# Three-layer transformer forward: gated convolution, sparse attention, mLSTM, FFNs

A Trainium2 kernel in Tile, and a series of changes to it. Each change is traced through the code, then its result is given.

The kernel carries 256 tokens as two row blocks `x[b]` of 128 partitions through `mixer_a`, `ffn(0)`, `nsa`, `ffn(1)`, `mixer_b` and `ffn(2)`. Most weights stream through `raw` slots, are split into high and low `F32R` parts by ScalarE and VectorE, and `mm3` accumulates three matmuls per tile in PSUM. The two attention mixers and the mLSTM run as software pipelines: `pipeline` calls each stage for item `i - lag` at step `i`, and hooks insert other work at fixed steps. Between `ffn` tiles, `ada` builds the modulation columns `mod` and the gates `gt`. All tiles come from tagged pools with fixed slot counts, and Tile derives the semaphores and slot waits from the reads and writes that the code makes.

## The inputs

The reference program's inputs, by name, type and shape:

~~~text
x: float32 [1, 256, 1024]
a_norm: float32 [1, 1024]
a_w_in: float32 [1, 1024, 3072]
a_conv: float32 [1, 3, 1024]
a_w_out: float32 [1, 1024, 1024]
kv_norm: float32 [1024]
w_kv: float32 [1024, 1536]
cmp_pe_k: float32 [32, 64]
cmp_w1_k: float32 [2048, 256]
cmp_w2_k: float32 [256, 64]
cmp_pe_v: float32 [32, 64]
cmp_w1_v: float32 [2048, 256]
cmp_w2_v: float32 [256, 64]
b_norm: float32 [1, 1024]
b_w_qg: float32 [1, 1024, 1072]
b_w_o: float32 [1, 1024, 1024]
f_norm: float32 [2, 1024]
f_w_gu: float32 [2, 1024, 5632]
f_w_down: float32 [2, 2816, 1024]
final_norm: float32 [1024]
c_2: float32 [1, 1024]
g_mix_2: float32 [1, 1024]
w_in_2: float32 [1, 1024, 3592]
w_conv_2: float32 [1, 4, 1024]
b_conv_2: float32 [1, 1024]
b_igate_2: float32 [1, 4]
b_fgate_2: float32 [1, 4]
q_norm_g_2: float32 [1, 64]
k_norm_g_2: float32 [1, 64]
mlstm_norm_g_2: float32 [1, 512]
w_out_2: float32 [1, 1024, 1024]
g_ffn_2: float32 [1, 1024]
w_gate_2: float32 [1, 1024, 2816]
w_up_2: float32 [1, 1024, 2816]
w_down_2: float32 [1, 2816, 1024]
w_ada_2: float32 [1, 1024, 6144]
b_ada_2: float32 [1, 6144]
~~~

## The kernel

This version passes the check below. Parts that the changes do not touch are left out, as marked.

~~~python
import math
from contextlib import ExitStack
import numpy as np
import concourse.bass as bass
import concourse.tile as tile
from concourse import mybir
from concourse._compat import with_exitstack
F32 = mybir.dt.float32
F32R = mybir.dt.float32r
AF = mybir.ActivationFunctionType
OP = mybir.AluOpType
AX = mybir.AxisListType
T, D, F = 256, 1024, 2816
NJ = F // 256
NEG = -1.0e30
SLOPES = [2.0 ** (-8.0 * (h + 1) / 16.0) for h in range(16)]
CFG = dict(raw=5, hl=10, xt=4, s4=6, s2=14, s1=8, mm=2, acc=4, tp=2, cmph=1, q01=2, q21=4, lag1=2, lag2=4,
           ada0=5, adas=1, mch=(6, 7, 3, 4, 5), ach=(0, 1, 2), mlag=(0, 1, 3), alag=(0, 2, 3), dnx=0, mpos=0,
           pab=(6, 3, 7), kvp=1, qp=1)
def _pieces():
    p = [("a_in", c, h) for c in (2, 4, 3, 5, 0, 1) for h in range(2)]
    p += [("a_out", c, h) for c in range(2) for h in range(2)]
    for j in range(NJ):
        p += [("gu0", j, h) for h in range(2)] + [("dn0", j, 0)]
    p += [("kv", c, h) for c in range(3) for h in range(2)]
    p += [("w1k", 0, h) for h in range(2)] + [("w1v", 0, h) for h in range(2)]
    p += [("qg", c, h) for c in range(3) for h in range(2)]
    p += [("wo", c, h) for c in range(2) for h in range(2)]
    for j in range(NJ):
        p += [("gu1", j, h) for h in range(2)] + [("dn1", j, 0)]
    p += [("ada", c, h) for c in range(12) for h in range(2)]
    p += [("w_in", c, h) for c in range(8) for h in range(2)]
    p += [("w_out", c, h) for c in range(2) for h in range(2)]
    for j in range(NJ):
        p += [("gu2", j, h) for h in range(2)] + [("dn2", j, 0)]
    return {k: i for i, k in enumerate(p)}
PIECES = _pieces()
WIDTH = {("qg", 1): 304, ("qg", 2): 256, ("w_in", 6): 264, ("w_in", 7): 256}
Q_ORDER = [4 * (2 * (c // 4) + s) + c % 4 for c in range(8) for s in range(2)]
_COLS = [("a_norm", 8), ("f_norm0", 8), ("kv_norm", 8), ("b_norm", 8), ("f_norm1", 8), ("g_mix", 8),
         ("g_ffn", 8), ("a_conv", 24), ("w_conv", 32), ("b_conv", 8), ("mlstm_g", 4), ("q_g", 1),
         ("k_g", 1), ("cT", 8), ("pe_k", 16), ("pe_v", 16), ("b_if", 8)]
COL = {}
# ... lines 44 to 47 left out
NCOL = _o
_TABS = [("ident", 128), ("ones", 128), ("R", 256), ("lnc", 256), ("mask", 256), ("triu", 256),
         ("Rc", 32), ("slope", 16), ("qscale", 8)]
TAB = {}
# ... lines 52 to 55 left out
NTAB = _o
def _tables():
    t = np.zeros((128, NTAB), np.float32)
    q = np.arange(128)[:, None]
    k = np.arange(256)[None, :]
    t[:, TAB["ident"]] = np.eye(128)
    t[:, TAB["ones"]] = 1.0
    dist = q + 128 - k
# ... lines 64 to 74 left out
    t[:, TAB["slope"]] = np.array([SLOPES[h] for h in Q_ORDER])[None, :]
    for cc in range(8):
        for s in range(2):
            t[s * 64:(s + 1) * 64, TAB["qscale"].start + cc] = 0.125 / SLOPES[Q_ORDER[2 * cc + s]]
    return t
class Net:
    def __init__(self, ctx, tc, wall, cols, tabs, w2, rows, x, out, stop=99, cfg=None):
        self.tc, self.nc = tc, tc.nc
        self.wall, self.rows, self.xin, self.out, self.stop = wall, rows, x, out, stop
        cfg = dict(CFG, **(cfg or {}))
        nc = self.nc
        e = ctx.enter_context
        self.cn = e(tc.tile_pool(name="cn", bufs=1))
        self.wp = e(tc.tile_pool(name="wp", bufs=1))
        self.ac = e(tc.tile_pool(name="ac", bufs=1))
        self.ps = e(tc.tile_pool(name="ps", bufs=1, space=bass.MemoryType.PSUM))
        self.cfg = cfg
        self.cache, self.rawc = {}, {}
        self.x = [self.cn.tile([128, D], F32, name=f"x{b}") for b in range(2)]
        self.ident = self.cn.tile([128, 128], F32, name="ident")
        nc.scalar.dma_start(self.ident, tabs[:, :128])
        self.cols = self.cn.tile([128, NCOL], F32, name="cols")
        nc.scalar.dma_start(self.cols, cols)
        for b in range(2):
            for h in range(2):
                nc.sync.dma_start(self.x[b][:, h * 512:(h + 1) * 512],
                                  x[b * 128:(b + 1) * 128, h * 512:(h + 1) * 512])
            if b == 0:
                self.raw(("a_in", 2, 0), 0)
                self.raw(("a_in", 2, 0), 1)
        self.tabs = self.cn.tile([128, NTAB - 128], F32, name="tabs")
        self.tabs_in = tabs
        self.w2_in = w2
        self.mhalf = self.cn.tile([128, 8], F32, name="mhalf")
        nc.gpsimd.memset(self.mhalf, -0.5)
    def tab(self, n):
        s = TAB[n]
        return self.tabs[:, s.start - 128:s.stop - 128]
    def col(self, n, i=None, m=1):
        s = COL[n]
        return self.cols[:, s] if i is None else self.cols[:, s.start + i:s.start + i + m]
    def s4(self, name, shape=None, dt=F32):
        return self.ac.tile([128, 1056] if shape is None else shape, dt, name=name, tag="s4", bufs=self.cfg["s4"])
    def s2(self, name, shape=None, dt=F32):
        return self.ac.tile([128, 512] if shape is None else shape, dt, name=name, tag="s2", bufs=self.cfg["s2"])
    def s1(self, name, shape=None, dt=F32):
        return self.ac.tile([128, 256] if shape is None else shape, dt, name=name, tag="s1", bufs=self.cfg["s1"])
    def sm(self, name, w, bufs=4):
        return self.ac.tile([128, w], F32, name=name, tag=f"sm_{name}", bufs=bufs)
    def xt(self, name):
        return self.ac.tile([128, 8, 128], F32R, name=name, tag="xt", bufs=self.cfg["xt"])
    def pm(self, shape=None):
        return self.ps.tile(shape or [128, 512], F32, name="pm", tag="pm", bufs=self.cfg["mm"])
    def pa(self, shape=None):
        return self.ps.tile(shape or [128, 512], F32, name="pa", tag="pa", bufs=self.cfg["acc"])
    def pt(self, shape=None):
        return self.ps.tile(shape or [128, 4, 128], F32, name="pt", tag="pt", bufs=self.cfg["tp"])
    def raw(self, key, sub):
        k = key + (sub,)
        if k not in self.rawc:
            n = 2 * WIDTH.get(key[:2], 512)
            t = self.wp.tile([128, n], F32, name="raw", tag="raw", bufs=self.cfg["raw"])
            self.nc.sync.dma_start(t, self.wall[PIECES[key]][:, sub * n:(sub + 1) * n])
            self.rawc[k] = t
        return self.rawc[k]
    def split(self, hi, lo, src):
        return self.nc.scalar.copy(hi, src), self.nc.vector.tensor_sub(lo, src, hi.bitcast(F32))
    def w(self, key, sub):
        k = key + (sub,)
        if k not in self.cache:
            n = 2 * WIDTH.get(key[:2], 512)
            r = self.raw(key, sub)
            if key[0] in ("dn0", "dn1") and 2 * NJ - 4 <= 2 * key[1] + sub < 2 * NJ - 4 + self.cfg["dnx"]:
                hi, lo = self.s4("hi4", [128, n], F32R), self.s4("lo4", [128, n], F32R)
            else:
                hi = self.wp.tile([128, n], F32R, name="hi", tag="hi", bufs=self.cfg["hl"])
                lo = self.wp.tile([128, n], F32R, name="lo", tag="lo", bufs=self.cfg["hl"])
            gain = {"kv": "kv_norm", "qg": "b_norm"}.get(key[0])
            if gain is None:
                self.split(hi, lo, r)
            else:
                for i in range(2):
                    s = slice(i * n // 2, (i + 1) * n // 2)
                    g = self.col(gain, 4 * key[2] + 2 * sub + i)
                    self.nc.scalar.activation(hi[:, s], r[:, s], AF.Copy, scale=g)
                    self.nc.vector.scalar_tensor_tensor(lo[:, s], r[:, s], g, hi[:, s].bitcast(F32), op0=OP.mult,
# ... lines 161 to 163 left out
    def mm3(self, ps, xh, xl, wh, wl, start, stop):
        mm = self.nc.tensor.matmul
        mm(ps, xh, wh, start=start, stop=False)
        mm(ps, xh, wl, start=False, stop=False)
        mm(ps, xl, wh, start=False, stop=stop)
    def proj(self, ps, x, wname, c, kts=range(8), ends=(0, 7)):
        xh, xl = x
        n = WIDTH.get((wname, c), 512)
        for kt in kts:
            hi, lo = self.w((wname, c, kt // 4), (kt % 4) // 2)
            o = (kt % 2) * n
            self.mm3(ps, xh[:, kt, :], xl[:, kt, :], hi[:, o:o + n], lo[:, o:o + n], kt == ends[0], kt == ends[1])
    def pipeline(self, items, stages, lags, hooks={}):
        for i in range(len(items) + lags[-1]):
            if i in hooks:
                hooks[i]()
            for f, lag in zip(stages, lags):
                if 0 <= i - lag < len(items):
                    f(*items[i - lag])
    def rstd_of(self, parts, eps):
        nc = self.nc
        t = self.sm("ms", 1)
        nc.vector.tensor_scalar(t, parts[:, 0:1], parts[:, 1:2], eps, op0=OP.add, op1=OP.add)
        r = self.sm("rstd", 1, bufs=8)
        nc.gpsimd.tensor_tensor(r, t, self.mhalf[:, 0:1], op=OP.pow)
        return r
    def squares(self, b, parts, h):
        j = self.s2("sqj")
        self.nc.scalar.activation(j, self.x[b][:, h * 512:(h + 1) * 512], AF.Square, scale=1.0 / 32.0,
                                  accum_out=parts[:, h:h + 1])
    def transposed(self, src4, evac):
        p = self.pt()
        for i, s in enumerate(src4):
            self.nc.tensor.transpose(p[:, i, :], s, self.ident)
        return evac(p)
    def xT_half(self, b, h, dst, gain=None, src=None, affine=None):
        nc = self.nc
        src = self.x[b] if src is None else src
        p = self.pt()
        for i in range(4):
            k = h * 4 + i
            o = (i if src is not self.x[b] else k) * 128
            nc.tensor.transpose(p[:, i, :], src[:, o:o + 128], self.ident)
        hl = [d[:, h * 4:h * 4 + 4, :] for d in dst]
        if gain is None and affine is None:
            return self.split(*hl, p)
        t = self.s2("xg", [128, 4, 128])
        if affine is None:
            nc.vector.tensor_mul(t, p, gain[:, h * 4:h * 4 + 4].unsqueeze(2).to_broadcast([128, 4, 128]))
        else:
            for i in range(4):
                k = h * 4 + i
                if i % 2:
                    nc.scalar.activation(t[:, i, :], p[:, i, :], AF.Identity, scale=affine[0][:, k:k + 1],
                                         bias=affine[1][:, k:k + 1])
                else:
                    nc.vector.tensor_scalar(t[:, i, :], p[:, i, :], affine[0][:, k:k + 1], affine[1][:, k:k + 1],
                                            op0=OP.mult, op1=OP.add)
        return self.split(*hl, t)
    def norm(self, gain, eps, post=None):
        X, R, parts = {}, {}, {}
        def after(b, h, bank):
            if h == 0:
                X[b] = self.xt("xh"), self.xt("xl")
                parts[b] = self.sm("parts", 2)
            xs = self.x[b][:, h * 512:(h + 1) * 512]
            if bank is not None:
                self.nc.vector.tensor_add(xs, xs, bank)
            self.xT_half(b, h, X[b], gain)
            self.squares(b, parts[b], h)
            if h == 1:
                r = self.rstd_of(parts[b], eps)
                R[b] = post(r) if post else r
        return after, X, R
    def norm_mod(self, aff, eps, gate=None, fin=None):
        nc = self.nc
        X, parts, later = {}, {}, []
        def after(b, h, bank):
            if h == 0:
                parts[b] = self.sm("parts4", 4)
            hs = slice(h * 512, (h + 1) * 512)
            xs = self.x[b][:, hs]
            if gate is None:
                nc.vector.tensor_add(xs, xs, bank)
            else:
                t = self.s2("gy")
                nc.vector.tensor_mul(t, bank, gate[:, hs])
                nc.vector.tensor_add(xs, xs, t)
            self.squares(b, parts[b][:, :2], h)
            if fin is not None:
                nc.vector.tensor_mul(xs, xs, fin[h])
                self.squares(b, parts[b][:, 2:], h)
            if h == 0:
                return
            if fin is None:
                rr = self.rstd_of(parts[b], eps)
            else:
                t, u = self.sm("ms", 1), self.sm("ms", 1)
                nc.vector.tensor_scalar(t, parts[b][:, 0:1], parts[b][:, 1:2], eps, op0=OP.add, op1=OP.add)
                nc.vector.scalar_tensor_tensor(u, t, 1.0e-6, parts[b][:, 2:3], op0=OP.mult, op1=OP.add)
                nc.vector.tensor_add(u, u, parts[b][:, 3:4])
                rr, r = self.sm("rstd", 1, bufs=8), self.sm("rstd", 1, bufs=8)
                nc.gpsimd.tensor_tensor(rr, u, self.mhalf[:, 0:1], op=OP.pow)
                nc.gpsimd.tensor_tensor(r, t, self.mhalf[:, 0:1], op=OP.pow)
            X[b] = self.xt("xh"), self.xt("xl")
            for k in range(2):
                ks = slice(k * 512, (k + 1) * 512)
                xn = self.s2("xn")
                nc.vector.tensor_scalar(xn, self.x[b][:, ks], rr, None, op0=OP.mult)
                self.marks = self.xT_half(b, k, X[b], src=xn, affine=aff)
            if fin is not None:
                later.append((b, r))
        def finish():
            for b, r in later:
                nc.vector.tensor_scalar(self.x[b], self.x[b], r, None, op0=OP.mult)
        return after, X, finish
    def ffn(self, layer, x, rs, after, between=None):
        nc = self.nc
        acc = [[self.pa() for _ in range(2)] for _ in range(2)]
        hts = {}
        def gu(b, j):
            p = self.pm()
            self.proj(p, x[b], f"gu{layer}", j)
            sg, h = self.s1("sg"), self.s1("hh")
            if rs is None:
                nc.scalar.activation(sg, p[:, :256], AF.Silu)
                nc.vector.tensor_mul(h, sg, p[:, 256:])
            else:
                nc.scalar.activation(sg, p[:, :256], AF.Silu, scale=rs[b])
                nc.vector.scalar_tensor_tensor(h, sg, rs[b], p[:, 256:], op0=OP.mult, op1=OP.mult)
            q = self.pt([128, 2, 128])
            for i in range(2):
                nc.tensor.transpose(q[:, i, :], h[:, i * 128:(i + 1) * 128], self.ident)
            hh, hl = self.s1("hth", [128, 2, 128], F32R), self.s1("htl", [128, 2, 128], F32R)
            self.split(hh, hl, q)
            hts[b, j] = (hh, hl)
        def dn(b, j):
            hh, hl = hts.pop((b, j))
            last = j == NJ - 1
            for n, i in ((0, 0), (0, 1), (1, 0), (1, 1)) if last else ((0, 0), (1, 0), (0, 1), (1, 1)):
                hi, lo = self.w((f"dn{layer}", j, 0), i)
                self.mm3(acc[b][n], hh[:, i, :], hl[:, i, :], hi[:, n * 512:(n + 1) * 512],
                         lo[:, n * 512:(n + 1) * 512], j == 0 and i == 0, last and i == 1)
                if last and i == 1:
                    after(b, n, acc[b][n])
        for j in range(NJ):
            gu(0, j)
            if j:
                dn(0, j - 1)
            if j == NJ - 1:
                dn(0, j)
            gu(1, j)
            if j:
                dn(1, j - 1)
            if between:
                between(j)
        dn(1, NJ - 1)
    def mixer_a(self, after):
        nc = self.nc
        def post(r):
            r2 = self.sm("r2", 1)
            nc.vector.tensor_mul(r2, r, r)
            return r, r2
# ... lines 327 to 335 left out
        Y = [(self.xt("yh"), self.xt("yl")) for b in range(2)]
# ... lines 337 to 347 left out
        for c in (2, 4, 3, 5, 0, 1):
            for b in range(2):
# ... lines 350 to 352 left out
                if c in (2, 3):
                    t = self.s2("csb")
                    nc.scalar.activation(t, p, AF.Copy, scale=RS[b][1])
                    csb[b] = t
                elif c in (4, 5):
                    cv = self.s2("cv")
                    nc.vector.tensor_mul(cv, p, csb[b])
                    q = self.pt()
                    for i in range(4):
                        nc.tensor.transpose(q[:, i, :], cv[:, i * 128:(i + 1) * 128], self.ident)
                    nc.scalar.copy(cvT[h][:, :, 2 + 128 * b:130 + 128 * b], q)
                    conv(b, h)
                else:
                    t = self.s2("bsb")
                    nc.scalar.activation(t, p, AF.Copy, scale=RS[b][0])
                    q = self.pt()
                    for i in range(4):
                        nc.tensor.transpose(q[:, i, :], t[:, i * 128:(i + 1) * 128], self.ident)
                    y = self.s2("y", [128, 4, 128])
                    nc.vector.tensor_mul(y, q, us[b, h])
                    self.split(Y[b][0][:, h * 4:h * 4 + 4, :], Y[b][1][:, h * 4:h * 4 + 4, :], y)
        self.outproj(Y, "a_out", after)
    def outproj(self, Y, name, after):
        for c in range(2):
            for b in range(2):
                p = self.pa()
                self.proj(p, Y[b], name, c)
                after(b, c, p)
    def nsa(self, X, R, after):
        nc, cf = self.nc, self.cfg
        tp, cp = nc.tensor.transpose, nc.scalar.copy
        XD = [self.s4("xd", [128, 4, 240]) for _ in range(2)]
        KT = self.s4("kT", [128, 2, 2, 256])
        V = [self.s2("v", [128, 2, 256]) for _ in range(2)]
        QT = {}
        w2 = self.s2("w2", [128, 2, 2, 128])
        nc.scalar.dma_start(w2, self.w2_in)
        for c in range(3):
            for b in range(2):
                p = self.pm() if b or not cf["kvp"] else self.pa()
                self.proj(p, X[b], "kv", c)
                if c == 0:
                    for s in range(2):
                        t = self.s2("dup", [128, 4, 2, 64])
                        nc.scalar.activation(t, p[:, s * 256:(s + 1) * 256].rearrange("p (g d) -> p g d", g=4)
                                             .unsqueeze(2).to_broadcast([128, 4, 2, 64]), AF.Copy, scale=R[b])
                        q = self.pt()
                        for g in range(4):
                            tp(q[:, g, :], t[:, g].rearrange("p a d -> p (a d)"), self.ident)
                        pe = self.col("pe_k" if s == 0 else "pe_v")
                        for half in range(2):
                            hs = slice(half * 64, half * 64 + 64)
                            lo = max(0, 128 * b - 16 * half)
                            hi = min(240, 128 * b + 128 - 16 * half)
                            o = lo - (128 * b - 16 * half)
                            m = (hi - lo) // 16
# ... lines 409 to 412 left out
                else:
# ... lines 414 to 416 left out
                    nc.vector.tensor_scalar(V[b][:, i, :], p[:, 256:], R[b], None, op0=OP.mult)
                    q = self.pt([128, 2, 128])
                    for g in range(2):
                        tp(q[:, g, :], t[:, g * 128:(g + 1) * 128], self.ident)
                    cp(KT[:, :, i, b * 128:(b + 1) * 128], q)
        KC = self.sm("kc", 64, bufs=1)
        VC = self.s2("vc", [128, 2, 2, 128])
        nc.gpsimd.memset(KC, 0.0)
        nc.gpsimd.memset(VC, 0.0)
        def compress(s):
# ... lines 427 to 442 left out
            if s == 0:
                kp = self.pm([128, 60])
                for hh in range(2):
                    nc.tensor.matmul(kp, w2[:, 0, hh, :], h3[:, hh, :], start=hh == 0, stop=hh == 1)
                for k in range(2):
                    ks = slice(k * 64, (k + 1) * 64)
                    nc.vector.tensor_copy(KC[ks].rearrange("p (a s n) -> p a s n", a=2, s=2)[:, :, k, :15],
                                          kp[ks].rearrange("p (a s n) -> p a s n", a=2, s=2)[:, :, k])
            else:
                vr = self.s2("vr", [128, 2, 2, 2, 2, 32])
                nc.gpsimd.memset(vr, 0.0)
                for hh in range(2):
                    nc.vector.tensor_copy(vr[:, hh, :, :, :, :15],
                                          h3[:, hh].rearrange("p (a s n) -> p a s n", a=2, s=2).unsqueeze(2)
                                          .to_broadcast([128, 2, 2, 2, 15]))
                vp = self.pm([128, 2, 64])
                for a in range(2):
                    for hh in range(2):
                        nc.tensor.matmul(vp[:, a, :], vr[:, hh, a].rearrange("p c s n -> p (c s n)"),
                                         w2[:, 1, hh, :64], start=hh == 0, stop=hh == 1)
                for c2 in range(2):
                    for k in range(2):
                        ps = slice(c2 * 64 + k * 32, c2 * 64 + k * 32 + 32)
                        nc.vector.tensor_copy(VC[ps, :, c2, k * 64:(k + 1) * 64], vp[ps])
        GE = {}
        def query(c, b):
            if c == 1:
                QT[b] = self.s4("qT", [128, 8, 128])
            p = self.pm() if b or not cf["qp"] else self.pa()
            self.proj(p[:, :WIDTH.get(("qg", c), 512)], X[b], "qg", c)
            if c == 1:
                nr = self.sm("nr", 1)
                nc.vector.tensor_scalar(nr, R[b], -1.0, None, op0=OP.mult)
                e = self.sm("ge", 48, bufs=2)
                nc.scalar.activation(e, p[:, 256:304], AF.Exp, scale=nr)
                nc.vector.tensor_scalar(e, e, 1.0, None, op0=OP.add)
                GE[b] = e.rearrange("p (h c) -> p h c", c=3)
            n, k = (4, 0) if c == 0 else (2, 2 + 2 * c)
            t = self.s2("qsb")
            nc.scalar.activation(t[:, :n * 128], p[:, :n * 128], AF.Copy, scale=R[b])
            q = self.pt()
            for i in range(n):
                tp(q[:, i, :], t[:, i * 128:(i + 1) * 128], self.ident)
            nc.vector.tensor_mul(QT[b][:, k:k + n, :], q[:, :n], self.tab("qscale")[:, k:k + n]
                                 .unsqueeze(2).to_broadcast([128, n, 128]))
        query(1, 0)
        compress(0)
        query(1, 1)
        query(0, 0)
        compress(1)
        query(2, 0)
        Y, PCT = {}, {}
        def cmp_branch(b):
            sp = self.pa([128, 8, 2, 16])
            for c in range(8):
                nc.tensor.matmul(sp[:, c], QT[b][:, c, :], KC[:, (c // 4) * 32:(c // 4) * 32 + 32],
                                 start=True, stop=True)
            sc = self.s1("sc", [128, 16, 15])
            Rc = self.tab("Rc").rearrange("p (b n) -> p b n", b=2)[:, b, :15]
            nc.vector.tensor_add(sc, sp.rearrange("p c s n -> p (c s) n")[:, :, :15],
                                 Rc.unsqueeze(1).to_broadcast([128, 16, 15]))
            nc.vector.tensor_mul(sc, sc, self.tab("slope").unsqueeze(2).to_broadcast([128, 16, 15]))
            mx = self.sm("cmx", 16)
            nc.vector.tensor_reduce(mx, sc, AX.X, OP.max)
            nc.vector.tensor_scalar(mx, mx, -1.0e20, None, op0=OP.max)
            nc.vector.tensor_sub(sc, sc, mx.unsqueeze(2).to_broadcast([128, 16, 15]))
            nc.scalar.activation(sc, sc, AF.Exp)
            sw = self.sm("csw", 16)
            nc.vector.tensor_reduce(sw, sc, AX.X, OP.add)
            nc.vector.tensor_scalar(sw, sw, 1.0e-30, None, op0=OP.max)
            nc.vector.tensor_mul(sw, sw, GE[b][:, :, 0])
            nc.vector.reciprocal(sw, sw)
            pc = self.s2("pc", [128, 4, 4, 32])
            nc.gpsimd.memset(pc, 0.0)
            nc.vector.tensor_mul(pc.rearrange("p g i n -> p (g i) n")[:, :, :15], sc,
                                 sw.unsqueeze(2).to_broadcast([128, 16, 15]))
            q = self.pt()
            for g in range(4):
                tp(q[:, g, :], pc[:, g].rearrange("p i n -> p (i n)"), self.ident)
            PCT[b] = self.s2("pcT", [128, 4, 128])
            cp(PCT[b], q)
        for b in range(2):
# ... lines 525 to 527 left out
            def scores(c, s, b=b, nk=nk):
# ... lines 529 to 532 left out
                P = self.s2("P", [128, 2, nk])
                nm, sums = self.sm("nm", 2), self.sm("sums", 2)
                Rt = self.tab("R")[:, 256 - nk:]
                for r in range(2):
                    nc.vector.tensor_tensor_reduce(P[:, r, :], sp[:, r, :], Rt, -SLOPES[h], 3.0e38, OP.add,
                                                   OP.min, nm[:, r:r + 1])
                    nc.scalar.activation(P[:, r, :], P[:, r, :], AF.Exp, bias=nm[:, r:r + 1], scale=-1.0,
                                         accum_out=sums[:, r:r + 1])
                nc.vector.tensor_mul(sums, sums, GE[b][:, 2 * c + s, 1:3])
                nc.vector.reciprocal(sums, sums)
                for r in range(2):
                    nc.vector.tensor_scalar(P[:, r, :], P[:, r, :], sums[:, r:r + 1], None, op0=OP.mult)
                st[c, s] = P
            def turn(c, s, b=b):
                P, nb = st[c, s], b + 1
                q = self.pt([128, 2, nb, 128])
                for r in range(2):
                    for k in range(nb):
                        tp(q[:, r, k, :], P[:, r, k * 128:(k + 1) * 128], self.ident)
                PT = self.s2("PT", [128, 2, nb, 128])
                cp(PT, q)
                st[c, s] = PT
            def values(c, s, b=b):
                g, i, nb, PT = 2 * (c // 4) + s, c % 4, b + 1, st.pop((c, s))
                if c % 4 == 0 and s == 0:
                    ops[0] = self.pm([128, 4, 128])
                o = ops[0][s * 64:s * 64 + 64, i, :]
                for r in range(2):
                    for k in range(nb):
                        nc.tensor.matmul(o, V[k][:, r, g * 64:(g + 1) * 64], PT[:, r, k, :],
                                         start=r == 0 and k == 0, stop=False, skip_group_check=True)
                if s == 1:
                    nc.tensor.matmul(ops[0][:, i, :], VC[:, c // 4, c % 2, :], PCT[b][:, c // 2, :], start=False,
                                     stop=True, skip_group_check=True)
                if i == 3 and s == 1:
                    cs = slice(c - 3, c + 1)
                    self.split(Y[b][0][:, cs, :], Y[b][1][:, cs, :], ops[0])
            hooks = {cf["cmph"]: lambda b=b: cmp_branch(b)}
            if b == 0:
                assert len({cf["cmph"], cf["q01"], cf["q21"]}) == 3
                hooks[cf["q01"]] = lambda: query(0, 1)
                hooks[cf["q21"]] = lambda: query(2, 1)
            self.pipeline([(c, s) for c in range(8) for s in range(2)], (scores, turn, values),
                          (0, cf["lag1"], cf["lag2"]), hooks)
        self.outproj(Y, "wo", after)
    def ada_setup(self):
        nc = self.nc
        t = self.sm("cs0", 8, bufs=1)
        self.cs = self.sm("cs", 8, bufs=1)
        nc.scalar.activation(t, self.col("cT"), AF.Tanh, scale=0.5)
        nc.vector.tensor_scalar(t, t, 0.5, 0.5, op0=OP.mult, op1=OP.add)
        nc.vector.tensor_mul(self.cs, t, self.col("cT"))
        self.mod = self.sm("mod", 48, bufs=1)
        self.gt = [self.cn.tile([128, D], F32, name=f"gt{i}") for i in range(2)]
    def ada(self, n):
        nc = self.nc
        acc = self.s2("ada")
        nc.gpsimd.memset(acc, 0.0)
        nc.scalar.dma_start(acc[0:1, :], self.rows[0:1, D + n * 512:D + (n + 1) * 512])
        for k in range(8):
            r = self.raw(("ada", n, k // 4), (k % 4) // 2)
            nc.vector.scalar_tensor_tensor(acc, r[:, (k % 2) * 512:(k % 2) * 512 + 512], self.cs[:, k:k + 1], acc,
                                           op0=OP.mult, op1=OP.add)
        part, h = divmod(n, 2)
        p = self.pt([128, 512])
        if part in (2, 5):
            nc.tensor.matmul(p, self.tab("ones"), acc, start=True, stop=True)
            nc.scalar.copy(self.gt[part // 3][:, h * 512:(h + 1) * 512], p)
        else:
            for j in range(4):
                nc.tensor.matmul(p[:, j:j + 1], acc[:, j * 128:(j + 1) * 128], self.tab("ones")[:, 0:1],
                                 start=True, stop=True)
            nc.vector.tensor_copy(self.mod[:, n * 4:n * 4 + 4], p[:, :4])
    def affine(self, shift, scale, gain):
        g = self.sm("G", 8, bufs=2)
        self.nc.vector.tensor_scalar(g, self.mod[:, scale * 8:scale * 8 + 8], 1.0, None, op0=OP.add)
        self.nc.vector.tensor_mul(g, g, gain)
        return g, self.mod[:, shift * 8:shift * 8 + 8]
    def mixer_b(self, X, after, finish):
        nc = self.nc
        tp, cp, mm = nc.tensor.transpose, nc.scalar.copy, nc.tensor.matmul
        V = nc.vector
        marks = self.marks
        gi, sp = {}, {}
        def gates(b, p):
            gi[b] = self.sm("gi", 8, bufs=2)
            V.tensor_add(gi[b], p, self.col("b_if"))
        def softplus(b):
            f = gi[b][:, 4:8]
            e, u, d, l = (self.sm(n, 4, bufs=2) for n in ("ge_", "gu_", "gd_", "gl_"))
            V.scalar_tensor_tensor(d, f, -1.0, f, op0=OP.mult, op1=OP.max)
            nc.scalar.activation(e, d, AF.Exp, scale=-1.0)
            V.tensor_scalar(u, e, 1.0, None, op0=OP.add)
            nc.scalar.activation(l, u, AF.Ln)
            V.tensor_scalar(d, u, -1.0, None, op0=OP.add)
            V.tensor_sub(d, e, d)
            V.reciprocal(u, u)
            V.tensor_mul(d, d, u)
            V.tensor_add(l, l, d)
            V.tensor_scalar(d, f, -1.0, 0.0, op0=OP.mult, op1=OP.max)
            sp[b] = self.sm("sp", 4, bufs=2)
            V.tensor_add(sp[b], l, d)
        nM, ac, eG = self.s1("nM"), self.sm("acol", 8, bufs=1), self.sm("eG", 8, bufs=1)
        def gate_rows():
# ... lines 637 to 655 left out
            M = bufs[src][0:4, 128:384]
            G = self.s1("G")
# ... lines 658 to 665 left out
        CI = [self.s4(f"ci{i}", [128, 4, 259]) for i in range(2)]
        QK = [self.s4(f"qk{i}", [128, 4, 256]) for i in range(2)]
        QA, KA = self.s4("qa", [128, 4, 256]), self.s4("ka", [128, 4, 256])
# ... lines 669 to 672 left out
        VA, VM, OG = {}, {}, {}
        Y = [(self.xt("zh"), self.xt("zl")) for b in range(2)]
# ... lines 675 to 686 left out
        def heads(b, pr):
            nb = b + 1
            tb = slice(b * 128, (b + 1) * 128)
            for hh in range(2):
# ... lines 691 to 700 left out
                SD = self.s1("SD", [128, 2, 128])
                V.scalar_tensor_tensor(SD[:, :nb], ss[:, 0, :nb], 128 ** -0.5, Dt[:, :nb], op0=OP.mult,
                                       op1=OP.mult)
                ml[b, h] = SD
        def mix(b, pr):
            nb = b + 1
            ph = self.pa([128, 2, 130])
# ... lines 708 to 730 left out
            ml[b, pr] = hm
        def turn_m(b, pr):
            q = self.pt([128, 2, 128])
            for hh in range(2):
# ... lines 735 to 739 left out
        def attend(b):
            nk, nb = 128 * (b + 1), b + 1
            st, ops = {}, {}
            def scores(c):
                sps = [self.pa([128, nk]) for _ in range(2)]
                P = self.s2("P", [128, 2, nk])
                nm, sums = self.sm("nm", 2), self.sm("sums", 2)
                for s in range(2):
                    hs = slice(s * 64, s * 64 + 64)
                    mm(sps[s], QA[hs, c, b * 128:(b + 1) * 128], KA[hs, c, :nk], start=True, stop=True)
                for s in range(2):
                    V.tensor_tensor_reduce(P[:, s, :], sps[s], self.tab("lnc")[:, 256 - nk:], -1.0, 3.0e38,
                                           OP.add, OP.min, nm[:, s:s + 1])
                    nc.scalar.activation(P[:, s, :], P[:, s, :], AF.Exp, bias=nm[:, s:s + 1], scale=-1.0,
                                         accum_out=sums[:, s:s + 1])
                V.reciprocal(sums, sums)
                for s in range(2):
                    V.tensor_scalar(P[:, s, :], P[:, s, :], sums[:, s:s + 1], None, op0=OP.mult)
                st[c] = P
            def turn(c):
                q = self.pt([128, 2, nb, 128])
                for s in range(2):
                    for k in range(nb):
                        tp(q[:, s, k, :], st[c][:, s, k * 128:(k + 1) * 128], self.ident)
                st[c] = self.s2("PT", [128, 2, nb, 128])
                cp(st[c], q)
            def values(c):
                if c == 0:
                    ops[0] = self.pm([128, 4, 128])
                for s in range(2):
                    h = 2 * c + s
                    for k in range(nb):
                        mm(ops[0][s * 64:s * 64 + 64, c, :], VA[k][:, h * 64:(h + 1) * 64], st[c][:, s, k, :],
                           start=k == 0, stop=k == nb - 1)
                if c == 3:
                    self.split(Y[b][0][:, :4, :], Y[b][1][:, :4, :], ops[0])
            self.pipeline([(c,) for c in range(4)], (scores, turn, values), self.cfg["alag"])
        def chunk(c):
            for b in range(2):
                p = self.pa() if b == 0 and c in self.cfg["pab"] else self.pm()
                self.proj(p[:, :WIDTH.get(("w_in", c), 512)], X[b], "w_in", c)
                tb = slice(b * 128, (b + 1) * 128)
                if c in (3, 4):
                    t = self.s2("cin")
                    cp(t, p)
                    q = self.pt()
                    for i in range(4):
                        tp(q[:, i, :], t[:, i * 128:(i + 1) * 128], self.ident)
                    cp(CI[c - 3][:, :, 3 + b * 128:131 + b * 128], q)
                    conv(b, c - 3)
                elif c == 5:
                    VM[b] = self.s2("vm", [128, 4, 130])
                    nc.gpsimd.memset(VM[b][:, :, 128:130], 1.0)
                    cp(VM[b][:, :, :128], p.rearrange("p (h d) -> p h d", h=4))
                elif c in (0, 1):
                    sq = self.s2("qsq")
                    nc.scalar.activation(sq, p, AF.Square, scale=0.125)
                    ss = self.sm("qss", 8)
                    V.tensor_reduce(ss, sq.rearrange("p (h d) -> p h d", h=8), AX.X, OP.add)
                    V.tensor_scalar(ss, ss, 1.0e-6, None, op0=OP.add)
                    r = self.sm("qr", 8)
                    nc.gpsimd.tensor_tensor(r, ss, self.mhalf, op=OP.pow)
                    t = self.s2("qn")
                    V.tensor_mul(t.rearrange("p (h d) -> p h d", h=8), p.rearrange("p (h d) -> p h d", h=8),
                                 r.unsqueeze(2).to_broadcast([128, 8, 64]))
                    q = self.pt()
                    for i in range(4):
                        tp(q[:, i, :], t[:, i * 128:(i + 1) * 128], self.ident)
                    nc.scalar.activation((QA if c == 0 else KA)[:, :, tb], q, AF.Copy,
                                         scale=qgs if c == 0 else self.col("k_g"))
                elif c == 2:
                    VA[b] = self.s2("va")
                    cp(VA[b], p)
                else:
                    if c == 6:
                        gates(b, p[:, 256:264])
                        OG[b] = self.s2("og")
                    o = OG[b][:, (c - 6) * 256:(c - 5) * 256]
                    nc.scalar.activation(o, p[:, :256], AF.Tanh, scale=0.5)
                    V.tensor_scalar(o, o, 1.0, None, op0=OP.add)
        mch, ach = self.cfg["mch"], self.cfg["ach"]
        for c in mch[:-1]:
            chunk(c)
        with self.tc.issue_after(marks[0].ins), self.tc.issue_after(marks[1].ins):
            for b in range(2):
                softplus(b)
            gate_rows()
            finish()
        chunk(mch[-1])
        for c in ach[:self.cfg["mpos"]]:
            chunk(c)
        self.pipeline([(b, pr) for b in range(2) for pr in range(2)], (heads, mix, turn_m), self.cfg["mlag"])
        for c in ach[self.cfg["mpos"]:]:
            chunk(c)
        for b in range(2):
            attend(b)
        for c in range(2):
            for b in range(2):
                p = self.pa()
                self.proj(p, Y[b], "w_out", c, kts=(4, 5, 6, 7, 0, 1, 2, 3), ends=(4, 3))
                after(b, c, p)
@with_exitstack
def kernel_body(ctx, tc, wall, cols, tabs, w2, rows, x, out, stop=99, cfg=None):
    nc = tc.nc
    n = Net(ctx, tc, wall, cols, tabs, w2, rows, x, out, stop, cfg)
    def dump():
        for b in range(2):
            nc.sync.dma_start(out[b * 128:(b + 1) * 128, :], n.x[b])
    after, X, RS = n.norm(n.col("f_norm0"), 1e-5)
    n.mixer_a(after)
    if stop == 1:
        return dump()
    n.ada_setup()
    after, X1, R1 = n.norm(None, 1e-5)
    a0, st = n.cfg["ada0"], n.cfg["adas"]
    first = {min(NJ - 1, st + i * (NJ - 1) // a0): i for i in range(a0)} if a0 else {}
    assert len(first) == a0
    n.ffn(0, X, RS, after, between=lambda j: n.ada(first[j]) if j in first else None)
    if stop == 2:
        return dump()
    after, X, RS = n.norm(n.col("f_norm1"), 1e-5)
    n.nsa(X1, R1, after)
    if stop == 3:
        return dump()
    fin = [n.s2(f"fin{h}") for h in range(2)]
    for h in range(2):
        nc.scalar.dma_start(fin[h], bass.AP(tensor=rows.tensor, offset=rows.offset + h * 512, ap=[[0, 128], [1, 512]]))
    hook = {}
    after, X1, finish = n.norm_mod(hook, 1e-5, fin=fin)
    def between(j):
        if a0 + j < 12:
            n.ada(a0 + j)
        if a0 + j == 12:
            hook[0], hook[1] = n.affine(0, 1, n.col("g_mix"))
    n.ffn(1, X, RS, after, between)
    if stop in (4, 5):
        finish()
        return dump()
    aff = n.affine(3, 4, n.col("g_ffn"))
    after, X, _ = n.norm_mod(aff, 1e-6, gate=n.gt[0])
    n.mixer_b(X1, after, finish)
    if stop == 6:
        return dump()
    def last(b, h, bank):
        hs = slice(h * 512, (h + 1) * 512)
        t = n.s2("gy")
        nc.vector.tensor_mul(t, bank, n.gt[1][:, hs])
        nc.vector.tensor_add(t, t, n.x[b][:, hs])
        nc.sync.dma_start(out[b * 128:(b + 1) * 128, hs], t)
    n.ffn(2, X, None, last)
def _proj(w, cols):
    w = w[:, cols]
    n = w.shape[1]
    out = np.zeros((2, 128, 2048), np.float32)
    out[:, :, :4 * n] = w.reshape(2, 4, 128, n).transpose(0, 2, 1, 3).reshape(2, 128, 4 * n)
    return out
def _gu(wg, wu, j):
    s = slice(j * 256, (j + 1) * 256)
    w = np.concatenate([wg[:, s], wu[:, s]], axis=1)
    return w.reshape(2, 4, 128, 512).transpose(0, 2, 1, 3).reshape(2, 128, 2048)
def _down(w, j):
    return w[j * 256:(j + 1) * 256].reshape(2, 128, 1024).transpose(1, 0, 2).reshape(128, 2048)
def _w1(w):
    return w.reshape(2, 16, 64, 256).transpose(0, 2, 1, 3).reshape(128, 2, 2048).transpose(1, 0, 2)
def _layout(i):
# ... lines 905 to 928 left out
    def fm(v):
        return v.reshape(-1, 128).T
    cols = np.zeros((128, NCOL), np.float32)
    def pe(v):
        return v.reshape(2, 16, 64).transpose(0, 2, 1).reshape(128, 16)
    vals = {"a_norm": fm(i["a_norm"][0]), "f_norm0": fm(i["f_norm"][0]), "kv_norm": fm(i["kv_norm"]),
# ... lines 935 to 937 left out
            "q_g": np.tile(i["q_norm_g_2"][0], 2)[:, None], "k_g": np.tile(i["k_norm_g_2"][0], 2)[:, None],
            "cT": fm(i["c_2"][0]), "pe_k": pe(i["cmp_pe_k"]), "pe_v": pe(i["cmp_pe_v"]),
            "b_if": np.tile(np.concatenate([i["b_igate_2"][0], i["b_fgate_2"][0]])[None], (128, 1))}
# ... lines 941 to 947 left out
def kernel(**inputs):
# ... lines 949 to 952 left out
    for name, a in _layout(inputs).items():
        arrays[f"in_{name}_dram"] = a
        args.append(nc.dram_tensor(f"in_{name}_dram", a.shape, mybir.dt.from_np(a.dtype), kind="ExternalInput").ap())
    args.append(nc.dram_tensor("out_0_dram", (T, D), F32, kind="ExternalOutput").ap())
# ... lines 957 to 961 left out
~~~

## The check

Each version is built for the chip and then run in the instruction-level simulator with its race detector on. The run must end, and the outputs must be finite and agree with the reference within bounds. A version can fail by a data race (a PSUM bank conflict among them), a semaphore race, a deadlock, NaN or inf, wrong values, a read of memory that it has not written, or a refusal by the build. The simulator fills memory that was never written with NaN and refuses most reads of bytes that still belong to an earlier tile. Tile gives a tile its slot at its first write; tiles of one tag take their slots in the order in which the code first writes them, while other ready work may be reordered; a deadlock over slots is found when the kernel is built.

## Change 1, to the kernel above

~~~diff
--- before.py
+++ after.py
@@ -561,10 +561,10 @@
                     for k in range(nb):
                         nc.tensor.matmul(o, V[k][:, r, g * 64:(g + 1) * 64], PT[:, r, k, :],
                                          start=r == 0 and k == 0, stop=False, skip_group_check=True)
-                if s == 1:
-                    nc.tensor.matmul(ops[0][:, i, :], VC[:, c // 4, c % 2, :], PCT[b][:, c // 2, :], start=False,
-                                     stop=True, skip_group_check=True)
                 if i == 3 and s == 1:
+                    for k in range(c - 3, c + 1):
+                        nc.tensor.matmul(ops[0][:, k % 4, :], VC[:, k // 4, k % 2, :], PCT[b][:, k // 2, :],
+                                         start=False, stop=True, skip_group_check=True)
                     cs = slice(c - 3, c + 1)
                     self.split(Y[b][0][:, cs, :], Y[b][1][:, cs, :], ops[0])
             hooks = {cf["cmph"]: lambda b=b: cmp_branch(b)}
~~~

The change moves the four matmuls that add `VC` times `PCT[b]` into `ops[0]` from the end of each column's own work to one loop just before `self.split`. Two things are to be checked: whether every column of `ops[0]` still holds its `V` sums with `has_written` set when its `VC` matmul runs, and whether `self.split` reads `ops[0]` only after all four late matmuls.

`ops[0]` is `[128, 4, 128]` in fp32, 512 values per partition, so it fills one 2 KiB bank. Each `values(c, s)` opens its column with `start=r == 0 and k == 0`, on partitions 0 to 63 for `s` equal to 0 and 64 to 127 for `s` equal to 1. The PSUM page of the Trainium skill states that such a matmul clears the `has_written` bits of the whole bank on the quadrants it writes, and that a matmul without the flag overwrites where the bit is clear.

So the two openings of column 1 clear column 0's bits in all four quadrants, those of column 2 clear column 1's, and those of column 3 clear column 2's. The new loop then runs with `start=False`. For `k % 4` of 0, 1 and 2 it meets clear bits and replaces the `V` sums with the `VC` product. Only column 3 accumulates.

`self.split` follows the loop and reads the bank that all four matmuls wrote, so Tile orders it after them. It copies three columns of every four without their `V` sums into `Y[b]`.

Verdict: it gives wrong values.

Result: the version gave wrong values.

~~~text
output 0 (1, 256, 1024): relative error 1.231e+00 (under 2e-2 is asked for); farthest at (0, 68, 982): 33.54130554199219 for -53.33799743652344
~~~

## Change 2, to the kernel above

~~~diff
--- before.py
+++ after.py
@@ -14,9 +14,9 @@
 NJ = F // 256
 NEG = -1.0e30
 SLOPES = [2.0 ** (-8.0 * (h + 1) / 16.0) for h in range(16)]
-CFG = dict(raw=5, hl=10, xt=4, s4=6, s2=14, s1=8, mm=2, acc=4, tp=2, cmph=1, q01=2, q21=4, lag1=2, lag2=4,
-           ada0=5, adas=1, mch=(6, 7, 3, 4, 5), ach=(0, 1, 2), mlag=(0, 1, 3), alag=(0, 2, 3), dnx=0, mpos=0,
-           pab=(6, 3, 7), kvp=1, qp=1)
+CFG = dict(raw=4, hl=10, xt=4, s4=6, s2=13, s1=10, mm=2, acc=4, tp=2, cmph=1, q01=2, q21=6, lag1=2, lag2=3,
+           ada0=5, adas=1, mch=(6, 3, 4, 7, 5), ach=(0, 1, 2), mlag=(0, 1, 2), alag=(0, 1, 2), dnx=3, mpos=0,
+           ptd=0, wch=(4, 5, 6, 7, 0, 1, 2, 3), pab=(6, 3), kvp=1, qp=1, cmpo=(0, 1))
 def _pieces():
     p = [("a_in", c, h) for c in (2, 4, 3, 5, 0, 1) for h in range(2)]
     p += [("a_out", c, h) for c in range(2) for h in range(2)]
@@ -389,7 +389,7 @@
         nc.scalar.dma_start(w2, self.w2_in)
         for c in range(3):
             for b in range(2):
-                p = self.pm() if b or not cf["kvp"] else self.pa()
+                p = self.pm() if b else self.pa()
                 self.proj(p, X[b], "kv", c)
                 if c == 0:
                     for s in range(2):
@@ -468,7 +468,7 @@
         def query(c, b):
             if c == 1:
                 QT[b] = self.s4("qT", [128, 8, 128])
-            p = self.pm() if b or not cf["qp"] else self.pa()
+            p = self.pm() if b else self.pa()
             self.proj(p[:, :WIDTH.get(("qg", c), 512)], X[b], "qg", c)
             if c == 1:
                 nr = self.sm("nr", 1)
@@ -569,7 +569,6 @@
                     self.split(Y[b][0][:, cs, :], Y[b][1][:, cs, :], ops[0])
             hooks = {cf["cmph"]: lambda b=b: cmp_branch(b)}
             if b == 0:
-                assert len({cf["cmph"], cf["q01"], cf["q21"]}) == 3
                 hooks[cf["q01"]] = lambda: query(0, 1)
                 hooks[cf["q21"]] = lambda: query(2, 1)
             self.pipeline([(c, s) for c in range(8) for s in range(2)], (scores, turn, values),
~~~

The change gives `CFG` new slot counts, lags, chunk orders and hook positions, and removes the reads of the `kvp` and `qp` switches and the assert on hook positions. Two things are to be checked: whether six `s4` slots serve the `hi4` and `lo4` pairs beside the other `s4` tiles in first-write order, and whether 13 `s2` slots cover the tiles live at once in `nsa` and `mixer_b`.

With `dnx=3` the test in `w` takes `2 * key[1] + sub` of 18, 19 and 20: three `hi4` and `lo4` pairs, six tiles of 4096 bytes in six slots of at least 4144, the size of a `CI` tile. At `j` equal to 10, `dn(0, 9)` and `dn(0, 10)` write them, and `dn(1, 9)` and `dn(1, 10)` read them last. In `ffn(0)` they precede the first writes of `XD`, `KT` and `QT`. In `ffn(1)` they follow `nsa`'s last use of those, and precede the six tiles `CI`, `QK`, `QA` and `KA`. No reader of a pair needs a later `s4` tile, so each wait for a slot ends.

In the `nsa` pipeline, lags `(0, 2, 3)` hold three `P` and two `PT`. With `V[0]`, `V[1]`, `VC` and `PCT[b]` that is nine, and `qsb` or `pc` makes ten of 13. In `mixer_b` two `OG` and two `VM` stay through the mLSTM; `attend` holds two `VA`, two `P` and two `PT` at lags `(0, 1, 2)`. Hooks at 1, 2 and 6 are distinct, so `query(0, 1)` and `query(2, 1)` both run. At step 6 `query(2, 1)` takes the second `pm` slot beside the open `ops[0]`, and its own reads free it.

Verdict: it passes the check.

Result: the version passed the check.

## Change 3, to the kernel above

~~~diff
--- before.py
+++ after.py
@@ -468,7 +468,7 @@
         def query(c, b):
             if c == 1:
                 QT[b] = self.s4("qT", [128, 8, 128])
-            p = self.pm() if b or not cf["qp"] else self.pa()
+            p = self.pm() if b else self.pa()
             self.proj(p[:, :WIDTH.get(("qg", c), 512)], X[b], "qg", c)
             if c == 1:
                 nr = self.sm("nr", 1)
@@ -567,13 +567,11 @@
                 if i == 3 and s == 1:
                     cs = slice(c - 3, c + 1)
                     self.split(Y[b][0][:, cs, :], Y[b][1][:, cs, :], ops[0])
-            hooks = {cf["cmph"]: lambda b=b: cmp_branch(b)}
+            hooks = {1: lambda b=b: cmp_branch(b)}
             if b == 0:
-                assert len({cf["cmph"], cf["q01"], cf["q21"]}) == 3
-                hooks[cf["q01"]] = lambda: query(0, 1)
-                hooks[cf["q21"]] = lambda: query(2, 1)
-            self.pipeline([(c, s) for c in range(8) for s in range(2)], (scores, turn, values),
-                          (0, cf["lag1"], cf["lag2"]), hooks)
+                hooks[2] = lambda: query(0, 1)
+                hooks[6] = lambda: query(2, 1)
+            self.pipeline([(c, s) for c in range(8) for s in range(2)], (scores, turn, values), (0, 2, 3), hooks)
         self.outproj(Y, "wo", after)
     def ada_setup(self):
         nc = self.nc
@@ -773,10 +771,10 @@
                            start=k == 0, stop=k == nb - 1)
                 if c == 3:
                     self.split(Y[b][0][:, :4, :], Y[b][1][:, :4, :], ops[0])
-            self.pipeline([(c,) for c in range(4)], (scores, turn, values), self.cfg["alag"])
+            self.pipeline([(c,) for c in range(4)], (scores, turn, values), (0, 1, 2))
         def chunk(c):
             for b in range(2):
-                p = self.pa() if b == 0 and c in self.cfg["pab"] else self.pm()
+                p = self.pa() if b == 0 and c in (6, 3) else self.pm()
                 self.proj(p[:, :WIDTH.get(("w_in", c), 512)], X[b], "w_in", c)
                 tb = slice(b * 128, (b + 1) * 128)
                 if c in (3, 4):
@@ -817,19 +815,16 @@
                     o = OG[b][:, (c - 6) * 256:(c - 5) * 256]
                     nc.scalar.activation(o, p[:, :256], AF.Tanh, scale=0.5)
                     V.tensor_scalar(o, o, 1.0, None, op0=OP.add)
-        mch, ach = self.cfg["mch"], self.cfg["ach"]
-        for c in mch[:-1]:
+        for c in (6, 3, 4, 7):
             chunk(c)
         with self.tc.issue_after(marks[0].ins), self.tc.issue_after(marks[1].ins):
             for b in range(2):
                 softplus(b)
             gate_rows()
             finish()
-        chunk(mch[-1])
-        for c in ach[:self.cfg["mpos"]]:
-            chunk(c)
-        self.pipeline([(b, pr) for b in range(2) for pr in range(2)], (heads, mix, turn_m), self.cfg["mlag"])
-        for c in ach[self.cfg["mpos"]:]:
+        chunk(5)
+        self.pipeline([(b, pr) for b in range(2) for pr in range(2)], (heads, mix, turn_m), (0, 1, 2))
+        for c in (0, 1, 2):
             chunk(c)
         for b in range(2):
             attend(b)
~~~

The change writes hook positions, lags and chunk orders into `nsa` and `mixer_b` as constants, some differing from the values in `CFG`. Two things are to be checked: whether the two `pm` slots suffice when `query(2, 1)` runs at step 6 with `ops[0]` open, and whether the `s1` and `s2` slots cover the tiles held across chunks (6, 3, 4, 7) and lags (0, 1, 2).

At lags `(0, 2, 3)` `values` of item 0 opens `ops[0]` at step 3, and item 7, `(3, 1)`, ends it with `self.split` at step 10; the second `ops[0]` opens at step 11. `query(0, 1)` takes a `pm` tile at step 2 and `query(2, 1)` one at step 6. Each query's `p` is last read by the activation into `t` in the same call. At step 6 `ops[0]` holds one slot and the query the other: two of two, and the query's own reads free its slot. Keys 1, 2 and 6 differ, so columns 0 to 3 and 6 to 7 of `QT[1]` are written before `b` equal to 1.

Chunk 6 opens two `OG` tiles in `s2`. Chunks 3 and 4 use `cin` until its transposes, and chunk 7 opens no `s1` or `s2` tile, as it fills the other half of `OG[b]`. Chunk 5 adds two `VM`, so four of 14 `s2` slots are held. In `s1`, `nM`, one `hm` kept for `turn_m` and four `SD` at lag 1, the lag that `mlag` already gave, make six of eight, and the `Dt` in use a seventh. `attend` holds two each of `VA`, `P` and `PT`.

Verdict: it passes the check.

Result: the version passed the check.

## Change 4, on top of change 3

~~~diff
--- before.py
+++ after.py
@@ -14,9 +14,6 @@
 NJ = F // 256
 NEG = -1.0e30
 SLOPES = [2.0 ** (-8.0 * (h + 1) / 16.0) for h in range(16)]
-CFG = dict(raw=5, hl=10, xt=4, s4=6, s2=14, s1=8, mm=2, acc=4, tp=2, cmph=1, q01=2, q21=4, lag1=2, lag2=4,
-           ada0=5, adas=1, mch=(6, 7, 3, 4, 5), ach=(0, 1, 2), mlag=(0, 1, 3), alag=(0, 2, 3), dnx=0, mpos=0,
-           pab=(6, 3, 7), kvp=1, qp=1)
 def _pieces():
     p = [("a_in", c, h) for c in (2, 4, 3, 5, 0, 1) for h in range(2)]
     p += [("a_out", c, h) for c in range(2) for h in range(2)]
@@ -81,7 +78,7 @@
     def __init__(self, ctx, tc, wall, cols, tabs, w2, rows, x, out, stop=99, cfg=None):
         self.tc, self.nc = tc, tc.nc
         self.wall, self.rows, self.xin, self.out, self.stop = wall, rows, x, out, stop
-        cfg = dict(CFG, **(cfg or {}))
+        cfg = dict(dict(raw=4, hl=10, xt=4, s4=6, s2=13, s1=10, mm=2, acc=4, tp=2), **(cfg or {}))
         nc = self.nc
         e = ctx.enter_context
         self.cn = e(tc.tile_pool(name="cn", bufs=1))
@@ -144,7 +141,7 @@
         if k not in self.cache:
             n = 2 * WIDTH.get(key[:2], 512)
             r = self.raw(key, sub)
-            if key[0] in ("dn0", "dn1") and 2 * NJ - 4 <= 2 * key[1] + sub < 2 * NJ - 4 + self.cfg["dnx"]:
+            if key[0] in ("dn0", "dn1") and 2 * key[1] + sub >= 2 * NJ - 4 and 2 * key[1] + sub < 2 * NJ - 1:
                 hi, lo = self.s4("hi4", [128, n], F32R), self.s4("lo4", [128, n], F32R)
             else:
                 hi = self.wp.tile([128, n], F32R, name="hi", tag="hi", bufs=self.cfg["hl"])
@@ -379,7 +376,7 @@
                 self.proj(p, Y[b], name, c)
                 after(b, c, p)
     def nsa(self, X, R, after):
-        nc, cf = self.nc, self.cfg
+        nc = self.nc
         tp, cp = nc.tensor.transpose, nc.scalar.copy
         XD = [self.s4("xd", [128, 4, 240]) for _ in range(2)]
         KT = self.s4("kT", [128, 2, 2, 256])
@@ -389,7 +386,7 @@
         nc.scalar.dma_start(w2, self.w2_in)
         for c in range(3):
             for b in range(2):
-                p = self.pm() if b or not cf["kvp"] else self.pa()
+                p = self.pm() if b else self.pa()
                 self.proj(p, X[b], "kv", c)
                 if c == 0:
                     for s in range(2):
@@ -846,10 +843,7 @@
         return dump()
     n.ada_setup()
     after, X1, R1 = n.norm(None, 1e-5)
-    a0, st = n.cfg["ada0"], n.cfg["adas"]
-    first = {min(NJ - 1, st + i * (NJ - 1) // a0): i for i in range(a0)} if a0 else {}
-    assert len(first) == a0
-    n.ffn(0, X, RS, after, between=lambda j: n.ada(first[j]) if j in first else None)
+    n.ffn(0, X, RS, after, between=lambda j: n.ada(j // 2) if j % 2 == 1 else None)
     if stop == 2:
         return dump()
     after, X, RS = n.norm(n.col("f_norm1"), 1e-5)
@@ -862,9 +856,9 @@
     hook = {}
     after, X1, finish = n.norm_mod(hook, 1e-5, fin=fin)
     def between(j):
-        if a0 + j < 12:
-            n.ada(a0 + j)
-        if a0 + j == 12:
+        if j < 7:
+            n.ada(5 + j)
+        if j == 7:
             hook[0], hook[1] = n.affine(0, 1, n.col("g_mix"))
     n.ffn(1, X, RS, after, between)
     if stop in (4, 5):
~~~

The change deletes `CFG`, keeps a short dict of slot counts with new values for `raw`, `s2` and `s1`, and writes the remaining settings as constants. Two things are to be checked: whether every key or name still read through `cfg`, `cf` or `CFG` is defined, and whether six `s4` slots serve the three `hi4` and `lo4` pairs of `dn0` and `dn1` beside the other `s4` tiles.

The short dict defines `raw`, `hl`, `xt`, `s4`, `s2`, `s1`, `mm`, `acc` and `tp`. The printed reads left are `self.cfg["s4"]`, `["s2"]`, `["s1"]` and `["xt"]` in the tile helpers, `["mm"]`, `["acc"]` and `["tp"]` in `pm`, `pa` and `pt`, `["raw"]` in `raw` and `["hl"]` in `w`: the same nine. The version it starts from already holds hooks, lags and chunk orders as constants, and this diff replaces `dnx`, `kvp`, `ada0` and `adas`, and with them `cf`. The `ada` indices stay 0 to 4 in `ffn(0)` and 5 to 11 in `ffn(1)`.

The test on `2 * key[1] + sub` admits 18, 19 and 20, three pairs and so six tiles. They are all live together at `j` equal to 10, from `dn(0, 10)` to `dn(1, 9)`, in six slots of at least 4144 bytes, the size of a `CI` tile, that each hold their 4096. For `dn0` they come before `XD`, `KT` and `QT`. For `dn1` they come after `nsa`'s last reads and before the six tiles `CI`, `QK`, `QA` and `KA`. Their readers need no later `s4` tile, so every slot comes free. The 13 `s2` slots cover the ten that the `nsa` pipeline holds: three `P`, two `PT`, `V[0]`, `V[1]`, `VC`, `PCT[b]`, and `qsb` or `pc`.

Verdict: it passes the check.

Result: the version passed the check.

## Change 5, to the kernel above

~~~diff
--- before.py
+++ after.py
@@ -14,8 +14,8 @@
 NJ = F // 256
 NEG = -1.0e30
 SLOPES = [2.0 ** (-8.0 * (h + 1) / 16.0) for h in range(16)]
-CFG = dict(raw=5, hl=10, xt=4, s4=6, s2=14, s1=8, mm=2, acc=4, tp=2, cmph=1, q01=2, q21=4, lag1=2, lag2=4,
-           ada0=5, adas=1, mch=(6, 7, 3, 4, 5), ach=(0, 1, 2), mlag=(0, 1, 3), alag=(0, 2, 3), dnx=0, mpos=0,
+CFG = dict(raw=5, hl=10, xt=4, s4=6, s2=14, s1=10, mm=2, acc=4, tp=2, cmph=1, q01=4, q21=4, lag1=2, lag2=3,
+           ada0=4, adas=1, mch=(6, 7, 3, 4, 5), ach=(0, 1, 2), mlag=(0, 1, 3), alag=(0, 2, 3), dnx=1, mpos=0,
            pab=(6, 3, 7), kvp=1, qp=1)
 def _pieces():
     p = [("a_in", c, h) for c in (2, 4, 3, 5, 0, 1) for h in range(2)]
@@ -569,7 +569,6 @@
                     self.split(Y[b][0][:, cs, :], Y[b][1][:, cs, :], ops[0])
             hooks = {cf["cmph"]: lambda b=b: cmp_branch(b)}
             if b == 0:
-                assert len({cf["cmph"], cf["q01"], cf["q21"]}) == 3
                 hooks[cf["q01"]] = lambda: query(0, 1)
                 hooks[cf["q21"]] = lambda: query(2, 1)
             self.pipeline([(c, s) for c in range(8) for s in range(2)], (scores, turn, values),
~~~

The change retunes `s1`, `q01`, `lag2`, `ada0` and `dnx` in `CFG` and removes the assert on `cmph`, `q01` and `q21`. Two things are to be checked: whether the pools fit in SBUF with `s1` at 10 and `hi4` and `lo4` taken from `s4`, and whether every column of `QT[1]` is written before the `scores` of `b` equal to 1 read it.

`s1` slots are 256 fp32, so two more add 2 KiB per partition. `hi4` and `lo4` take 4096 bytes inside `s4` slots of at least 4144, the size of a `CI` tile, so that tag does not grow. The `wp` pool needs 25 slots of 4096, 102,400 bytes; `xt`, `s4`, `s2` and `s1` need about 81,000; the `cn` tiles need under 23,000. That leaves about 7,000 of the roughly 208 KiB that the SBUF page of the Trainium skill calls usable for the small `sm` tiles.

`QT[1]` has eight columns. `query(1, 1)` writes 4 and 5, `query(2, 1)` writes 6 and 7, and `query(0, 1)`, with `n, k = (4, 0)`, writes 0 to 3. `q01` and `q21` are now both 4. `hooks[cf["q01"]] = lambda: query(0, 1)` is replaced at the same key by the `query(2, 1)` entry, and the assert that compared the keys is gone. `query(0, 1)` therefore never runs.

When `b` is 1, `cmp_branch` passes `QT[b][:, c, :]` to the matmul for `c` from 0. Columns 0 to 3 were never written in this tile, and its slot is of the `s4` tag that `XD` also uses, so the read meets an earlier tile's bytes.

Verdict: it reads memory that it has not written, or goes out of bounds.

Result: the version read memory that it had not written, or went out of bounds.

~~~text
RuntimeError: Attempt to read data for sbuf tensor qT_3041 (id: 582) accessed memory that's potentially conflicting with
  - xd_2559 (line 117, id: 497)
~~~
